# A change to a kernel

A Trainium2 kernel in raw Bass. Each change is traced through the code before it is run; then its result is given, and at the end why.

## The inputs

From the reference program:

~~~python
D_MODEL = 1024
BATCH = 1
SEQ = 256
DEPTH = 2
CHUNK = 64
N_MIXERS = 2
EPS = 1e-6
GDN_QK_HEADS = 8
GDN_V_HEADS = 16
GDN_HEAD_DIM = 128
GDN_QK_WIDTH = GDN_QK_HEADS * GDN_HEAD_DIM
GDN_V_WIDTH = GDN_V_HEADS * GDN_HEAD_DIM
GDN_CONV_CH = 2 * GDN_QK_WIDTH + GDN_V_WIDTH
GDN_IN_WIDTH = GDN_CONV_CH + GDN_V_WIDTH + 2 * GDN_V_HEADS
CONV_WIDTH = 4
FOX_HEADS = 16
FOX_HEAD_DIM = 64
FOX_WIDTH = FOX_HEADS * FOX_HEAD_DIM
FOX_IN_WIDTH = 4 * FOX_WIDTH + FOX_HEADS
Q_BLOCK = 128
N_LAYERS_A = (DEPTH + 1) // 2
N_LAYERS_B = DEPTH // 2
DEPTH_2 = 1
N_HEADS = 16
N_KV_HEADS = 2
GROUP = N_HEADS // N_KV_HEADS
HEAD_DIM = 64
WINDOW = 128
BLOCK = 128
ATTN_SCALE = 1.0 / math.sqrt(HEAD_DIM)
NEG_INF = -1e30
POOL_WINDOWS = (2, 4, 8, 16)
N_POOL_GROUPS = len(POOL_WINDOWS)
POOL_GROUP = 128
POOL_W = N_POOL_GROUPS * POOL_GROUP
Q_W = N_HEADS * HEAD_DIM
KV_W = N_KV_HEADS * HEAD_DIM
IN_W = Q_W + 2 * KV_W + POOL_W + 2 * D_MODEL
PEER_HEADS = 8
N_KEYS = 128
D_KEY = 256
def setup_inputs(seed=0):
    out = dict(first_inputs(seed))
    for name, value in second_inputs(seed + 1).items():
        if name != "x":
            out[name + "_2"] = value
    return out
def setup_inputs(seed=0):
    import zlib
    import numpy as np
    out = dict(_drawn_inputs(seed))
    spreads = {}
    factors = {'b_qn_w': 3.872, 'b_kn_w': 3.876, 'b_in_2': 2.671, 'attn_sinks_2': 6.22}
    for name, (base, spread) in spreads.items():
        noise = np.random.default_rng([zlib.crc32(name.encode()), seed]).standard_normal(out[name].shape)
        drawn = base * np.exp(spread * noise) if base else spread * noise
        out[name] = __import__('jax').numpy.asarray(drawn.astype(out[name].dtype))
    for name, factor in factors.items():
        out[name] = (out[name] * factor).astype(out[name].dtype)
    return out
~~~

## The kernel

This version passes the check below. Parts that the changes do not touch are left out, as marked.

~~~python
from contextlib import ExitStack
import concourse.bass as bass
from concourse import mybir
F32 = mybir.dt.float32
R32 = mybir.dt.float32r
U32 = mybir.dt.uint32
ALU = mybir.AluOpType
ACT = mybir.ActivationFunctionType
AX_X = mybir.AxisListType.X
P = 128
D = 1024
KC = D // P
S = 256
TT = S // P
TW = 256
NEG = -1.0e30
GQ = 8
GV = 16
GCONV = 4096
FH = 16
FD = 64
IN_BLOCKS = 30
# ... lines 23 to 29 stand in the diff
T_BOUT = T_BIN + 16
T_CIN = T_BOUT + 4
T_PUP = T_CIN + 15
# ... lines 33 to 36 left out
def program(nc, x, c, norm_w, ada_w, ada_b, a_w_in, a_conv_w, a_A_log, a_dt_bias, a_norm_w, a_w_out,
# ... lines 38 to 41 left out
    with ctx:
        def sb(name, shape, dt=F32):
            return ctx.enter_context(nc.sbuf_tensor(name, shape, dt))
        def sem(name):
            return ctx.enter_context(nc.semaphore(name))
        AR = sb("arena", [P, 32768])
# ... lines 48 to 53 left out
        CONDR = sb("cond_rows", [P, KC, P])
        def at(off, n, tensor=AR):
            return tensor[:, off:off + n]
        RAW = [at(0, 2048, RAW01), at(2048, 2048, RAW01), at(28672, 2048), at(30720, 2048)]
        RAW = [r.rearrange("p (k n) -> p k n", k=KC) for r in RAW]
        X = at(0, 2048).rearrange("p (a n) -> p a n", a=TT)
        GATE = at(2048, 2048).rearrange("p (l n) -> p l n", l=2)
        BLK = at(4096, 8192).rearrange("p (b t) -> p b t", t=S)
# ... lines 62 to 72 left out
        ones = small(128)
# ... lines 74 to 76 left out
        COLS = small(238)
# ... lines 78 to 85 left out
        MC = small(16)
        MC2 = small(2)
# ... lines 88 to 91 left out
        heads16 = small(3)
        eA = small(1)
# ... lines 94 to 98 left out
        pshare = small(768)
        NGT = pshare[:, 0:32].rearrange("p (c h) -> p c h", c=2)
        BT = pshare[:, 32:64].rearrange("p (c h) -> p c h", c=2)
        EGT = pshare[:, 64:80]
        NBE = pshare[:, 80:96]
        NM = pshare[:, 96:100].rearrange("p (g a) -> p g a", g=2)
        SUMS = pshare[:, 100:104].rearrange("p (g a) -> p g a", g=2)
        ESK = pshare[:, 104:108].rearrange("p (g a) -> p g a", g=2)
# ... lines 107 to 113 stand in the diff
        tile_done = sem("tile_done")
        bank_free = sem("bank_free")
        ada_free = sem("ada_free")
# ... lines 117 to 120 left out
        mod_T, mod_cols, mod_diag, gate_ready = (
            sem("mod_T"), sem("mod_cols"), sem("mod_diag"), sem("gate_ready"))
        x_ready = sem("x_ready")
        nt_ss, nt_ln, nt_rstd, nt_xn, nt_T, nt_h = (
            sem("nt_ss"), sem("nt_ln"), sem("nt_rstd"), sem("nt_xn"), sem("nt_T"), sem("nt_h"))
# ... lines 126 to 134 stand in the diff
            return [sem(f"{name}0"), sem(f"{name}1")]
        h_gb, h_row, h_eg, h_dta, h_dt, h_lt, h_xt, h_xm, h_xT, h_x0, h_vs, h_vT, h_bv, h_kd = (
            sem("h_gb"), sem("h_row"), sem("h_eg"), sem("h_dta"), sem("h_dt"), sem("h_lt"), sem("h_xt"),
            sem("h_xm"), sem("h_xT"), sem("h_x0"), sem("h_vs"), sem("h_vT"), sem("h_bv"), sem("h_kd"))
# ... lines 139 to 163 left out
        block = ctx.enter_context(nc.Block())
        def raw_slot(base, u):
            return (base + u) % 4
# ... lines 167 to 173 stand in the diff
            return 2 * n * stages * i + (2 * n * stage + n * (g + 1) + more)
        def tile_no(base, i, u):
            return 4 * i + (base - N_ADA + u + 1)
        def product_no(base, i, u):
            return tile_no(base, i, u) - (8 if base >= T_BIN else 0)
        def bank(base, u):
            return ps[(base - N_ADA + u) % 2]
        def conv_col(tap, b):
            return COLS[:, tap * 32 + b:tap * 32 + b + 1]
        CW, CN, CB, CP, CMX, CFF, CAN, CQN, CKN, CC = 0, 128, 144, 174, 178, 186, 194, 195, 196, 197
        CADA = 206
        VEC_ROWS = 110
        S1 = at(T0, 128)
# ... lines 187 to 201 left out
        BG = at(T0 + 10752, 512)
        TLY = AR[0:16, T0 + 9984:T0 + 10240]
        TLE = AR[0:16, T0 + 10240:T0 + 10496]
        TLL = AR[0:16, T0 + 10496:T0 + 10752]
# ... lines 206 to 217 left out
        LMASK = at(27648, 1024)
        nm1T = LMASK[:, 0:128]
        lvl = [LMASK[:, 128 * (j + 1):128 * (j + 2)] for j in range(6)]
# ... lines 221 to 226 stand in the diff
        aK, aVS = at(aq + 1536, 256), at(aq + 1792, 256)
        aVP = at(aq + 2048, 512).rearrange("p (a g n) -> p a g n", a=2, g=2)
        aNC = two(at(aq + 2560, 512))
# ... lines 230 to 281 left out
        @block.sync
        def _(sp):
            def load(base, i, u, w, col, rows=D):
                if base + u < N_ADA + 4:
                    sp.wait_ge(raw_free, 4 * i + (base + u + 1))
                else:
                    sp.wait_ge(lo_ready, 4 * i + (base + u - N_ADA - 3))
                k = rows // P
                src = w[:, bass.ds(col, TW)].rearrange("(k p) n -> p k n", p=P)
                sp.dma_start(RAW[raw_slot(base, u)][:, 0:k, :], src).then_inc(raw_in[raw_slot(base, u)], 16)
            def ada(u):
                load(0, 0, u, ada_w[0], TW * u)
            sp.sem_inc(raw_free, 4)
# ... lines 295 to 298 left out
            for src, n in vec_rows:
                dst = S2[r:r + n, :]
                if len(src.shape) == 3:
                    dst = dst.rearrange("r (q i) -> r q i", q=4)
                sp.dma_start(dst, src).then_inc(vec_in, 16)
                r += n
            for w in (b_qn_w, b_kn_w):
                for half in range(2):
                    sp.dma_start(S2[r:r + 1, half * FD:half * FD + FD], w).then_inc(vec_in, 16)
                r += 1
            sp.dma_start(S2[r:r + 8, :], c.rearrange("a (k p) -> (a k) p", p=P)).then_inc(vec_in, 16)
            sp.dma_start(S2[r + 8:r + 9, :], a_norm_w).then_inc(vec_in, 16)
            r += 9
            for l in range(2):
# ... lines 313 to 327 stand in the diff
            sp.dma_start(TWA, a_w_in[0, :, 6144:6176].rearrange("(k p) n -> p k n", p=P)).then_inc(rows_in, 16)
# ... lines 329 to 345 stand in the diff
            with sp.Fori(0, 4) as i:
                for u in range(4):
                    load(T_BIN, i, u, b_w_in[0], 4 * TW * i + TW * u)
            for u in range(4):
                load(T_BOUT, 0, u, b_w_out[0], TW * u)
            sp.wait_ge(x_ready, 2)
            sp.dma_start(FNW, first_final_w.unsqueeze(0).broadcast_to([P, D])).then_inc(fn_in, 16)
            with sp.Fori(0, 3) as i:
                for u in range(4):
                    load(T_CIN, i, u, w_in[0], 4 * TW * i + TW * u)
            sp.wait_ge(x_ready, 4)
            sp.dma_start(WG, w_pool_grp[0].rearrange("j c d -> c j d")).then_inc(wg_in, 16)
            for u in range(12, 15):
                load(T_CIN, 0, u, w_in[0], TW * u)
            for u in range(4):
                load(T_PUP, 0, u, w_pool_up[0], TW * u, rows=512)
# ... lines 362 to 365 left out
            def load_quads(u):
                sp.wait_ge(lo_ready, T_WQ + u - N_ADA - 3)
                slot = raw_slot(T_WQ, u)
                for q in range(4):
                    src = w_query[0, 256 * q:256 * q + 256, TW * u:TW * u + TW].rearrange("(k i) n -> i k n", i=32)
                    sp.dma_start(RAW[slot][32 * q:32 * q + 32, :, :], src).then_inc(raw_in[slot], 16)
# ... lines 372 to 377 left out
            sp.wait_ge(lo_ready, T_END - N_ADA)
            def load_experts(u, row):
                for q in range(4):
                    src = u_experts[0, row, 256 * q:256 * q + 256].rearrange("(a j) c -> j a c", j=32)
                    sp.dma_start(URAW[u][32 * q:32 * q + 32, :].rearrange("p (a c) -> p a c", a=4), src).then_inc(u_in[u], 16)
# ... lines 383 to 399 left out
        def _(pool):
# ... lines 401 to 451 left out
            for j in range(4):
                src = BLK[:, 10 + j, :]
                for m in range(j + 1):
# ... lines 455 to 458 left out
                    src = dst
# ... lines 460 to 466 left out
        def _(act):
            def exp_and_ln():
                act.preload_act_table_set("natural_log_exp_and_others")
            def hi(base, i, u, k=KC):
                slot = w_slot(base, u)
                act.wait_ge(raw_in[raw_slot(base, u)], raw_count(base, i, u))
                act.wait_ge(tile_done, tile_no(base, i, u))
                act.activation(WHI[:, slot, 0:k, :], RAW[raw_slot(base, u)][:, 0:k, :], ACT.Copy).then_inc(hi_ready, 1)
            def product(base, i, u):
                act.wait_ge(tile_done, tile_no(base, i, u) + 2)
            def split_half(r, half, src, k=KC):
                ks = slice(half * k // 2, (half + 1) * k // 2)
                act.activation(XHI[:, ks, :], src[:, ks, :], ACT.Copy).then_inc(xhi_ready, 1)
# ... lines 480 to 483 left out
            def statistics(r, eps):
# ... lines 485 to 488 left out
                act.activation(lnss, ss, ACT.Ln, scale=1.0 / D, bias=eps).then_inc(nt_ln, 1)
                act.wait_ge(nt_ln, r + 1)
                act.activation(rstd, lnss, ACT.Exp, scale=-0.5).then_inc(nt_rstd, 1)
            def norm(r, scale, shift, eps, used, split):
# ... lines 493 to 496 left out
                for k in range(KC):
                    if k % 2 == 0:
                        act.wait_ge(nt_T, 4 * tr + k // 2 + 1)
                    src = ps[2 + k // 2][:, (k % 2) * S:(k % 2) * S + S]
                    if shift is None:
                        ins = act.activation(H[:, k, :], src, ACT.Copy, scale=scale(k))
                    else:
                        ins = act.activation(H[:, k, :], src, ACT.Identity, scale=scale(k), bias=shift(k))
# ... lines 505 to 508 left out
                        split_half(split, k // (KC // 2), H)
            act.wait_ge(cols_ready, 1)
# ... lines 511 to 530 stand in the diff
            def convolve(i, n):
                hi(T_AIN, i, n + 2)
                product(T_AIN, i, n)
                act.activation(CR[n % 2], bank(T_AIN, n)[:, :], ACT.Copy).then_inc(bank_free, 1)
                act.wait_ge(bank_free, 4 * i + (n + 3))
                for b in range(2):
                    act.activation(CY[n % 2][:, b, :], CR[n % 2][:, b, :], ACT.Copy,
                                   scale=COLS[:, bass.ds(8 * i + (2 * n + b + 96), 1)]).then_inc(cv_y, 1)
# ... lines 539 to 546 left out
            for u in range(8):
                if u < 7:
                    hi(T_AIN + 16, 0, u + 2)
# ... lines 550 to 557 stand in the diff
                act.activation(SQ[g][:, 256:512], BLK[:, bass.ds(j + 8, 1), :], ACT.Square).then_inc(g_sq, 1)
            def norms_a(i, more=True):
                for g in range(2):
                    act.wait_ge(g_norm, 4 * i + (2 * g + 2))
                    act.wait_ge(g_sum, 2 * i + (g + 1))
                    act.activation(RN[g], ps[6 + g][:, :], ACT.Ln, bias=eps6).then_inc(g_ln, 1)
                    if more:
                        squares_a(2 * i + (g + 2), g)
                for g in range(2):
                    act.wait_ge(g_ln, 2 * i + (g + 3))
                    act.activation(RN[g], RN[g], ACT.Exp, scale=-0.5).then_inc(g_rn, 1)
# ... lines 569 to 571 left out
            with act.Fori(0, GQ // 2 - 1) as i:
                norms_a(i)
            norms_a(GQ // 2 - 1, False)
            def values(j):
                for g in range(2):
                    act.activation(VS[g], BLK[:, bass.ds(2 * j + (16 + g), 1), :], ACT.Copy).then_inc(h_vs, 1)
            def heads(i, more=True):
                for g in range(2):
                    act.wait_ge(h_row, nth(i, g))
                    act.activation(QD[g], ps[3 + 2 * g][:, 128:256], ACT.Exp).then_inc(h_eg, 1)
                act.wait_ge(g_k0, i + 1)
                act.activation(K0, ps[6][:, 0:128], ACT.Copy).then_inc(g_k0s, 1)
                for g in range(2):
                    act.wait_ge(h_dta, nth(i, g))
                    for cc in range(2):
                        act.activation(two(DT[g])[:, cc, :], two(DT[g])[:, cc, :], ACT.Exp,
                                       bias=NGT[:, cc, bass.ds(2 * i + g, 1)]).then_inc(h_dt, 1)
                for g in range(2):
                    act.wait_ge(h_vT, nth(i, g))
                    for cc in range(2):
                        act.activation(two(BV[g])[:, cc, :], ps[2 + 2 * g][:, cc * 128:cc * 128 + 128], ACT.Copy,
                                       scale=BT[:, cc, bass.ds(2 * i + g, 1)]).then_inc(h_bv, 1)
                act.wait_ge(g_k0s, i + 1)
                for g in range(2):
                    act.wait_ge(h_dt, nth(i, g, 2))
                    act.activation(KD[g], K0, ACT.Copy, scale=two(DT[g])[:, 0, 127:128]).then_inc(h_kd, 1)
# ... lines 598 to 659 left out
            def attention(i, it0, layer_b, more=True):
                if layer_b and more:
                    squares(i + 1)
                for g in range(2):
# ... lines 664 to 668 left out
                    if not layer_b:
                        act.activation(ESK[:, g, :], NM[:, g, :], ACT.Exp,
                                       bias=sink[:, bass.ds(2 * i + (2 * it0 - 16 + g), 1)]).then_inc(a_sk, 1)
# ... lines 672 to 688 left out
            def project(u0, i, u, func):
                hi(T_CIN + u0, i, u + 1, k=kof(T_CIN + u0 + u + 1) if u0 + u + 1 == 15 else KC)
                product(T_CIN + u0, i, u)
                for b in range(2):
                    blk = 8 * i + (2 * (u0 + u) + b)
                    ins = act.activation(BLK[:, bass.ds(blk, 1), :], bank(T_CIN + u0, u)[:, b * S:b * S + S], func,
                                         bias=COLS[:, bass.ds(blk + CB, 1)])
# ... lines 696 to 713 left out
            for j in range(4):
                act.activation(PO[:, j, :], ps[4 + j // 2][:, (j % 2) * S:(j % 2) * S + S], ACT.Copy,
                               scale=COLS[:, CP + j:CP + j + 1]).then_inc(c_pos, 1)
# ... lines 717 to 801 left out
        def _(v):
            def lo(base, i, u, k=KC):
                slot = w_slot(base, u)
                v.wait_ge(hi_ready, tile_no(base, i, u))
                v.tensor_tensor(WLO[:, slot, 0:k, :], RAW[raw_slot(base, u)][:, 0:k, :],
                                WHI[:, slot, 0:k, :].bitcast(F32), ALU.subtract).then_inc(lo_ready, 1)
# ... lines 808 to 825 left out
            def residual(base, u, l):
                product(base, 0, u)
                cols = slice((u % 4) * TW, (u % 4) * TW + TW)
                if l is not None:
                    v.wait_ge(res_m, pieces[0])
                    r3 = two(RES)
                    v.tensor_tensor(r3, two(bank(base, u)[:, :]), bcast(GATE[:, l, cols], 2), ALU.mult).then_inc(bank_free, 1)
                    v.wait_ge(bank_free, product_no(base, 0, u) + 2)
                    v.tensor_tensor(X[:, :, cols], X[:, :, cols], r3, ALU.add).then_inc(res_m, 1)
                else:
                    v.tensor_tensor(X[:, :, cols], X[:, :, cols], two(bank(base, u)[:, :]), ALU.add).then_inc(bank_free, 1)
# ... lines 837 to 842 left out
            v.sem_inc(ada_free, 2)
# ... lines 844 to 846 left out
            v.tensor_copy(CONDR[:, :, :], condT.unsqueeze(2).broadcast_to([P, KC, P])).then_inc(cond_ready, 1)
            v.wait_ge(x_in, 16)
            v.sem_inc(x_ready, 1)
            norm(0)
            def modulation(l, shift, scale, n):
                bias = COLS[:, CADA + 16 * l:CADA + 16 * l + 16]
                v.tensor_tensor(NSH[:, l, :], shift, bias[:, 0:8], ALU.add).then_inc(mod_cols, 1)
                v.scalar_tensor_tensor(NSC[:, l, :], scale, 1.0, bias[:, 8:16], ALU.add, ALU.add).then_inc(mod_cols, 1)
                v.wait_ge(mod_cols, n + 2)
                v.tensor_tensor(NSC[:, l, :], NSC[:, l, :], COLS[:, CN + 8 * l:CN + 8 * l + 8], ALU.mult).then_inc(mod_cols, 1)
            for n in range(8):
                v.wait_ge(raw_free, 4 + n + 1)
                if n:
                    v.wait_ge(mod_diag, n)
                v.tensor_tensor(DIAG, two(ps[n % 2][:, 0:TW]), bcast(ident, 2), ALU.mult).then_inc(ada_free, 1)
                v.wait_ge(ada_free, n + 3)
                v.tensor_reduce(MC[:, 2 * n:2 * n + 2], DIAG, AX_X, ALU.add).then_inc(mod_diag, 1)
            v.wait_ge(mod_diag, 8)
            v.wait_ge(cols_ready, 1)
            modulation(0, MC[:, 0:8], MC[:, 8:16], 0)
            split_x(0, H)
# ... lines 868 to 877 stand in the diff
            v.wait_ge(mod_cols, 4)
# ... lines 879 to 894 stand in the diff
                    v.wait_ge(cv_y, 8 * i + 2 * u + 2)
                    for n, (tap, b) in enumerate(((2, 0), (2, 1), (1, 0), (1, 1), (0, 0), (0, 1))):
# ... lines 897 to 899 left out
                        v.scalar_tensor_tensor(CY[u % 2][:, b, sh:S], CR[u % 2][:, b, 0:S - sh],
                                               COLS[:, bass.ds(8 * i + (2 * u + b + 32 * tap), 1)],
                                               CY[u % 2][:, b, sh:S], ALU.mult, ALU.add).then_inc(cv_acc, 1)
# ... lines 903 to 912 stand in the diff
            v.sem_inc(g_norm, 4)
            with v.Fori(0, GQ // 2) as i:
# ... lines 915 to 919 left out
            v.wait_ge(g_norm, 4 + 2 * GQ)
            def begin(j):
                v.tensor_scalar(QT.unsqueeze(1), BLK[:, bass.ds(j, 1), :], 1.0, None, ALU.mult).then_inc(g_qk, 1)
                v.tensor_scalar(KT.unsqueeze(1), BLK[:, bass.ds(j + 8, 1), :], 1.0, None, ALU.mult).then_inc(g_qk, 1)
                for g in range(2):
                    v.tensor_scalar(GBh[g], BG, ident[:, bass.ds(2 * j + g, 1)], None, ALU.mult).then_inc(h_gb, 1)
            def heads(i, more=True):
                for g in range(2):
                    v.wait_ge(h_eg, nth(i, g))
                    v.wait_ge(h_out, nth(i, g))
                    v.tensor_tensor(two(DT[g]), two(ps[3 + 2 * g][:, 0:256]), bcast(negu, 2), ALU.add).then_inc(h_dta, 1)
# ... lines 931 to 938 left out
                v.wait_ge(g_qk, 2 * i + 2)
# ... lines 940 to 949 left out
                    v.tensor_tensor(xt, two(LT[g]), bcast(nm1T, 2), ALU.mult).then_inc(h_xm, 1)
                for g in range(2):
# ... lines 952 to 965 stand in the diff
                    for g in range(2):
                        v.wait_ge(h_p, nth(i, g, 1, j, 6))
# ... lines 968 to 973 left out
                for g in range(2):
                    v.wait_ge(h_s3, nth(i, g, 1, 2, 4))
                    v.wait_ge(h_bv, nth(i, g, 2))
                    v.scalar_tensor_tensor(R1[g], ps[3 + 2 * g][:, 0:128], NBE[:, bass.ds(2 * i + g, 1)],
                                           BV[g][:, 128:256], ALU.mult, ALU.add).then_inc(h_og, 1)
# ... lines 979 to 984 left out
                for g in range(2):
                    v.wait_ge(h_og, nth(i, g, 1, 1, 2))
                    zb = ZB[:, bass.ds(2 * i + g, 1), :]
# ... lines 988 to 997 stand in the diff
                for u in range(4):
                    lo(T_AOUT + 4 * kh, 0, u + 1)
            v.wait_ge(tile_done, 32 + 2)
            v.wait_ge(gate_ready, 2)
            for t in range(TT):
                for h in range(2):
                    v.tensor_tensor(RES, ps[2 + 2 * t + h][:, :], GATE[:, 0, h * 512:h * 512 + 512], ALU.mult).then_inc(aout_T, 1)
                    v.wait_ge(aout_T, 2 * t + h + 1)
                    v.tensor_tensor(X[:, t, h * 512:h * 512 + 512], X[:, t, h * 512:h * 512 + 512], RES, ALU.add).then_inc(res_m, 1)
                    v.wait_ge(res_m, 2 * t + h + 1)
# ... lines 1008 to 1015 stand in the diff
            v.wait_ge(tail_T, 2)
            v.tensor_scalar(fY, ps[2][0:16, 0:256], heads16[0:16, 2:3], None, ALU.add).then_inc(b_y, 1)
# ... lines 1018 to 1022 left out
            for cc in range(2):
                v.tensor_tensor_scan(NCB[0:16, cc * 128:cc * 128 + 128], ones[0:16, :], fL[:, cc * 128:cc * 128 + 128],
                                     0.0 if cc == 0 else NCB[0:16, 127:128], ALU.mult, ALU.add).then_inc(b_y, 1)
# ... lines 1026 to 1044 left out
            def attention(i, it0, layer_b, more=True):
# ... lines 1046 to 1056 left out
                for g in range(2):
# ... lines 1058 to 1060 left out
                    else:
                        v.wait_ge(a_sk, nth(i, g, more=2 * (it0 - 8)))
                        v.tensor_tensor(SUMS[:, g, :], SUMS[:, g, :], ESK[:, g, :], ALU.add).then_inc(a_sm, 1)
# ... lines 1064 to 1295 left out
        def _(pe):
            mm = pe.matmul
            x_round = [0]
            def x_halves(kk, k=KC):
                if kk % (k // 2) == 0:
                    pe.wait_ge(x_split, 2 * x_round[0] + kk // (k // 2) + 1)
            def columns_tile(base, i, u, k=KC):
                slot = w_slot(base, u)
                pe.wait_ge(lo_ready, tile_no(base, i, u))
# ... lines 1305 to 1314 left out
            def tokens_tile(base, i, u):
                slot = w_slot(base, u)
                pe.wait_ge(lo_ready, tile_no(base, i, u))
                pe.wait_ge(bank_free, product_no(base, i, u))
                o = bank(base, u)
                for t in range(TT):
                    for kk in range(KC):
                        if t == 0:
                            x_halves(kk)
                        for n, (xx, w) in enumerate(((XHI, WHI), (XLO, WHI), (XHI, WLO))):
                            ins = mm(o[:, t * TW:t * TW + TW], xx[:, kk, t * P:t * P + P], w[:, slot, kk, :],
                                     start=(kk == 0 and n == 0), stop=(kk == KC - 1 and n == 2))
                ins.then_inc(tile_done, 1)
            def norm(r):
                pe.wait_ge(nt_xn, 2 * (r if r < 2 else r - 1) + 2)
                for k in range(KC):
                    for t in range(TT):
                        ins = pe.transpose(ps[2 + k // 2][:, (k % 2) * S + t * P:(k % 2) * S + t * P + P],
                                           XN[:, t, k * P:k * P + P], ident)
                    if k % 2:
# ... lines 1335 to 1342 stand in the diff
            with pe.Fori(0, 2) as i:
                for u in range(4):
                    pe.wait_ge(raw_in[u], 16 * i + 16)
                    pe.wait_ge(ada_free, 4 * i + (u + 1))
                    for kk in range(KC):
# ... lines 1348 to 1360 stand in the diff
            for j in range(2):
                for kk in range(KC):
                    ins = mm(ps[2][0:16, j * 256:j * 256 + 256], TWA[:, kk, 16 * j:16 * j + 16], H[:, kk, :],
                             start=(kk == 0), stop=(kk == KC - 1))
            ins.then_inc(tail_T, 1)
            x_round[0] = 0
# ... lines 1367 to 1383 stand in the diff
                B_ = [ps[3], ps[5]]
                for g in range(2):
                    pe.wait_ge(h_gb, nth(i, g))
                    pe.wait_ge(h_oln, nth(i, g))
                    mm(B_[g][:, :], ones, GBh[g], start=True, stop=True).then_inc(h_row, 1)
                pe.wait_ge(g_qk, 2 * i + 2)
                for cc in range(2):
                    kc = KT[:, cc * 128:cc * 128 + 128]
                    mm(ps[7][:, cc * 128:cc * 128 + 128], kc, kc, start=True, stop=True)
                    ins = mm(ps[7][:, 256 + cc * 128:384 + cc * 128], kc, QT[:, cc * 128:cc * 128 + 128], start=True, stop=True)
                ins.then_inc(g_kk, 1)
                pe.transpose(ps[6][:, 0:128], KT[:, 0:128], ident).then_inc(g_k0, 1)
                for g in range(2):
                    pe.wait_ge(h_vs, nth(i, g))
# ... lines 1398 to 1410 stand in the diff
                    pe.wait_ge(h_xt, nth(i, g))
                    for cc in range(2):
                        ins = pe.transpose(A_[g][:, cc * 128:cc * 128 + 128], XX[g][:, 256 + cc * 128:384 + cc * 128], ident)
                    ins.then_inc(h_xT, 1)
                for j in range(6):
                    for g in range(2):
# ... lines 1417 to 1420 left out
                        for cc in range(2):
                            ins = mm(A_[g][:, cc * 128:cc * 128 + 128], LT[g][:, cc * 128:cc * 128 + 128],
# ... lines 1423 to 1433 left out
                for g in range(2):
                    pe.wait_ge(h_xx, nth(i, g, 1, 5, 6))
                    mm(A_[g][:, 0:128], XX[g][:, 256:384], BV[g][:, 0:128], start=True, stop=True).then_inc(h_s3, 1)
                for g in range(2):
                    pe.wait_ge(h_c3, nth(i, g, 1, 0, 3))
                    pe.wait_ge(h_kd, nth(i, g))
                    mm(A_[g][:, 128:256], KD[g], VN[g][:, 0:128], start=True, stop=True).then_inc(h_s3, 1)
                for g in range(2):
                    pe.wait_ge(h_c3, nth(i, g, 1, 1, 3))
                    mm(B_[g][:, 0:128], KT[:, 128:256], S1h[g], start=True, stop=True).then_inc(h_s3, 1)
                for g in range(2):
                    pe.wait_ge(h_og, nth(i, g, 1, 0, 2))
                    mm(B_[g][:, 128:256], XX[g][:, 384:512], R1[g], start=True, stop=True).then_inc(h_s3, 1)
                for g in range(2):
# ... lines 1448 to 1452 left out
                    mm(A_[g][:, 128:256], VN[g][:, 128:256], AT[g][:, 128:256], start=False, stop=True).then_inc(h_o, 1)
                for g in range(2):
                    pe.wait_ge(h_sq, nth(i, g))
                    mm(B_[g][:, 0:256], ones, SQo[g], start=True, stop=True).then_inc(h_oss, 1)
            for kh in range(2):
                x_round[0] = 1 + kh
                if kh == 0:
                    pe.wait_ge(h_orn, GV)
                for u in range(4):
                    slot = w_slot(T_AOUT, u)
                    pe.wait_ge(lo_ready, tile_no(T_AOUT + 4 * kh, 0, u))
                    for t in range(TT):
                        o = ps[2 + 2 * t + u // 2][:, (u % 2) * TW:(u % 2) * TW + TW]
                        for kk in range(KC):
                            if t == 0:
                                x_halves(kk)
                            for n, (xx, w) in enumerate(((XHI, WHI), (XLO, WHI), (XHI, WLO))):
                                ins = mm(o, xx[:, kk, t * P:t * P + P], w[:, slot, kk, :],
# ... lines 1471 to 1477 stand in the diff
                    columns_tile(T_BIN, i, u)
            for kk in range(KC):
                ins = mm(ps[2][0:16, 0:256], TWB[:, kk, :], H[:, kk, :], start=(kk == 0), stop=(kk == KC - 1))
            ins.then_inc(tail_T, 1)
            pe.wait_ge(b_y, 5)
            def squares(j, first=False):
                pe.wait_ge(a_sq, 2 * j + 2)
                mm(ps[0][:, :], bd64, aSQ, start=True, stop=True).then_inc(a_ss, 1)
# ... lines 1486 to 1659 left out
~~~

## The check

Each version is built for the chip and then run in the instruction-level simulator with its race detector on. The run must end, and the outputs must be finite and agree with the reference within bounds. A version can fail by a data race, a semaphore race, a deadlock, NaN or inf, wrong values, a read of memory that it has not written, or a refusal by the build. The simulator fills memory that was never written with NaN and refuses most reads of bytes that still belong to an earlier tile. The race detector takes semaphore waits and drains, with what follows from them, as order. Queue order serves between TensorE's matmuls and transposes, except in the row-tile case below; on another engine it does not order a compute instruction's write after an earlier compute instruction's read, whatever the distance. It also counts as data races, when nothing orders them, two engines on one PSUM bank and 32-partition quadrant, reads included; two matmuls from different row tiles of one tiling mode into one bank and quadrant; and two Pool instructions in which different Q7 cores both read or both write the same 16 partitions, the cores being counted from each operand's start partition. A wait on an engine's compute instruction covers its earlier compute instructions. Most reads of SBUF or PSUM bytes last written under another tensor's name are refused, padding included.

## Change 1, to the kernel above

~~~diff
--- before.py
+++ after.py
@@ -23,7 +23,7 @@
 PH = 8
 TK = 16
 NK = 128
-N_ADA = 12
+N_ADA = 8
 T_AIN = N_ADA
 T_AOUT = T_AIN + 24
 T_BIN = T_AOUT + 8
@@ -107,7 +107,8 @@
         RC = pshare[:, 108:112].rearrange("p (g a) -> p g a", g=2)
         HKT = pshare.rearrange("p (a t) -> p a t", a=3)
         ps = [ctx.enter_context(nc.psum_tensor(f"ps{b}", [P, 512], F32)) for b in range(8)]
-        x_in, conv_in, vec_in, rows_in = sem("x_in"), sem("conv_in"), sem("vec_in"), sem("rows_in")
+        x_in, vec_in, rows_in, bias_in = sem("x_in"), sem("vec_in"), sem("rows_in"), sem("bias_in")
+        gate_in = sem("gate_in")
         raw_in = [sem(f"raw_in{s}") for s in range(4)]
         raw_free = sem("raw_free")
         hi_ready, lo_ready = sem("hi_ready"), sem("lo_ready")
@@ -126,9 +127,8 @@
         xhi_ready, x_split = sem("xhi_ready"), sem("x_split")
         out_done = sem("out_done")
         cv_y, cv_acc, cv_out = sem("cv_y"), sem("cv_acc"), sem("cv_out")
-        tail_T, tail_sig, tail_y, tail_e, tail_l, tail_g, tail_scan, tail_tr, tail_col, tail_eg, tail_nbe = (
-            sem("tail_T"), sem("tail_sig"), sem("tail_y"), sem("tail_e"), sem("tail_l"), sem("tail_g"),
-            sem("tail_scan"), sem("tail_tr"), sem("tail_col"), sem("tail_eg"), sem("tail_nbe"))
+        tail_T, tail_act, tail_dve, tail_tr, tail_nbe = (
+            sem("tail_T"), sem("tail_act"), sem("tail_dve"), sem("tail_tr"), sem("tail_nbe"))
         g_sq, g_sum, g_ln, g_rn, g_norm, g_qk, g_kk, g_k0, g_k0s, g_kks = (
             sem("g_sq"), sem("g_sum"), sem("g_ln"), sem("g_rn"), sem("g_norm"), sem("g_qk"), sem("g_kk"), sem("g_k0"), sem("g_k0s"), sem("g_kks"))
         def pair(name):
@@ -167,7 +167,8 @@
         def raw_count(base, i, u):
             n = base + u
             quads = 48 * ((n - T_WQ) // 4 + 1) if n >= T_WQ else 0
-            return 16 * i + (16 * (n // 4 + 1) + (16 * GQ if n >= T_AOUT and n % 4 >= 2 else 0) + quads)
+            gates = (0, 0, 32 + 16 * GQ, 32)[n % 4] if n >= T_AOUT else 0
+            return 16 * i + (16 * (n // 4 + 1) + gates + quads)
         def w_slot(base, u):
             return (base - N_ADA + u) % 2
         def nth(i, g, n=1, stage=0, stages=1, more=0):
@@ -221,6 +222,7 @@
         negu = temp(128)
         strict = temp(128)
         DIAG = two(at(26624, 256))
+        GATEW = [at(4096 + 2048 * u, 2048).rearrange("p (k n) -> p k n", k=KC) for u in range(4)]
         aq = T0 + 4096
         aSQ, aRN = at(aq, 512), at(aq + 512, 512)
         aQ = two(at(aq + 1024, 512))
@@ -313,15 +315,12 @@
                 sp.dma_start(S2[r:r + 16, :], ada_b[l, 0:2 * D].rearrange("(k p) -> k p", p=P)).then_inc(vec_in, 16)
                 r += 16
             assert r == VEC_ROWS
-            sp.dma_start(S1, a_conv_w.rearrange("a i (b p) -> (a i b) p", p=P)).then_inc(conv_in, 16)
+            sp.dma_start(S1, a_conv_w.rearrange("a i (b p) -> (a i b) p", p=P)).then_inc(vec_in, 16)
             sp.dma_start(X, x.rearrange("b (a p) n -> p (b a) n", p=P)).then_inc(x_in, 16)
             ada(2)
             ada(3)
-            with sp.Fori(0, 2) as i:
-                for u in range(4):
-                    load(4, i, u, ada_w[0], 4 * TW * i + TW * (u + 4))
-            for l in range(2):
-                sp.dma_start(GATE[:, l, :], ada_b[l:l + 1, 2 * D:3 * D].broadcast_to([P, D])).then_inc(rows_in, 16)
+            for u in range(4):
+                load(4, 0, u, ada_w[0], TW * (u + 4))
             sp.dma_start(rowf, attn_sinks).then_inc(rows_in, 16)
             for j, v in enumerate((a_A_log, a_dt_bias, b_f_bias)):
                 sp.dma_start(heads16[0:16, j:j + 1], v.rearrange("a h -> h a")).then_inc(rows_in, 16)
@@ -329,17 +328,29 @@
             sp.dma_start(TWB, b_w_in[0, :, 4096:4112].rearrange("(k p) n -> p k n", p=P)).then_inc(rows_in, 16)
             for u in range(4):
                 load(T_AIN, 0, u, a_w_in[0], TW * u)
+            for l in range(2):
+                sp.dma_start(GATE[:, l, :], ada_b[l:l + 1, 2 * D:3 * D].broadcast_to([P, D])).then_inc(bias_in, 16)
             with sp.Fori(0, 5) as i:
                 for u in range(4):
                     load(T_AIN + 4, i, u, a_w_in[0], 4 * TW * i + TW * (u + 4))
             for u in range(2):
                 load(T_AOUT, 0, u, a_w_out[0, 0:D, :], TW * u)
-            sp.wait_ge(lo_ready, T_AOUT - N_ADA)
+            for u in range(4):
+                if u < 2:
+                    sp.wait_ge(lo_ready, T_AOUT - N_ADA - 1 + u)
+                else:
+                    sp.wait_ge(raw_free, 4 + N_ADA + u - 1)
+                src = ada_w[0][:, 2 * D + TW * u:2 * D + TW * u + TW]
+                sp.dma_start(RAW[2 + u % 2], src.rearrange("(k p) n -> p k n", p=P)).then_inc(raw_in[2 + u % 2], 16)
             with sp.Fori(0, GQ) as i:
-                sp.wait_ge(raw_free, i + (4 + N_ADA))
+                sp.wait_ge(raw_free, i + (8 + N_ADA))
                 sp.dma_start(RAW[2], ada_w[1][:, bass.ds(TW * i, TW)].rearrange("(k p) n -> p k n", p=P)).then_inc(raw_in[2], 16)
-                sp.dma_start(RAW[3][:, :, 0:P], ada_w[1][:, bass.ds(P * i + 2 * D, P)].rearrange("(k p) n -> p k n", p=P)).then_inc(raw_in[3], 16)
-            sp.wait_ge(raw_free, 4 + N_ADA + GQ)
+            sp.wait_ge(raw_free, 8 + N_ADA + GQ)
+            sp.wait_ge(g_qk, 2 * GQ)
+            sp.wait_ge(h_vs, GV)
+            for u in range(4):
+                src = ada_w[1][:, 2 * D + TW * u:2 * D + TW * u + TW]
+                sp.dma_start(GATEW[u], src.rearrange("(k p) n -> p k n", p=P)).then_inc(gate_in, 16)
             for kh in range(2):
                 for u in range(2 if kh == 0 else 0, 4):
                     load(T_AOUT + 4 * kh, 0, u, a_w_out[0, kh * D:(kh + 1) * D, :], TW * u)
@@ -511,20 +522,20 @@
             act.activation(condT, COLS[:, CC:CC + 8], ACT.Silu).then_inc(cond_ready, 1)
             exp_and_ln()
             norm(0, lambda k: NSC[:, 0, k:k + 1], lambda k: NSH[:, 0, k:k + 1], eps6, 0, 0)
-            act.wait_ge(rows_in, 16 * 8)
+            act.wait_ge(rows_in, 16 * 6)
             act.activation(eA[0:16, :], heads16[0:16, 0:1], ACT.Exp)
             hi(T_AIN, 0, 0)
             hi(T_AIN, 0, 1)
             act.wait_ge(masks_a, 1)
             act.wait_ge(tail_T, 1)
-            act.activation(BG[0:16, 256:512], ps[2][0:16, 0:256], ACT.Sigmoid).then_inc(tail_sig, 1)
+            act.activation(BG[0:16, 256:512], ps[2][0:16, 0:256], ACT.Sigmoid).then_inc(tail_act, 1)
             exp_and_ln()
-            act.wait_ge(tail_y, 1)
-            act.activation(TLL, TLY, ACT.Abs).then_inc(tail_e, 1)
-            act.wait_ge(tail_e, 1)
-            act.activation(TLE, TLL, ACT.Exp, scale=-1.0).then_inc(tail_e, 1)
-            act.wait_ge(tail_e, 2)
-            act.activation(TLL, TLE, ACT.Ln, bias=ones[0:16, 0:1]).then_inc(tail_l, 1)
+            act.wait_ge(tail_dve, 1)
+            act.activation(TLL, TLY, ACT.Abs).then_inc(tail_act, 1)
+            act.wait_ge(tail_act, 2)
+            act.activation(TLE, TLL, ACT.Exp, scale=-1.0).then_inc(tail_act, 1)
+            act.wait_ge(tail_act, 3)
+            act.activation(TLL, TLE, ACT.Ln, bias=ones[0:16, 0:1]).then_inc(tail_act, 1)
             def silu(i, n):
                 act.wait_ge(cv_acc, 24 * i + (6 * n + 6))
                 act.activation(BLK[:, bass.ds(8 * i + 2 * n, 2), :], CY[n % 2], ACT.Silu).then_inc(cv_out, 1)
@@ -550,8 +561,8 @@
                 product(T_AIN + 16, 0, u)
                 act.activation(ZB[:, 2 * u:2 * u + 2, :], bank(T_AIN, u)[:, :], ACT.Silu).then_inc(bank_free, 1)
             exp_and_ln()
-            act.wait_ge(tail_col, 2)
-            act.activation(EGT, NGT[:, 1, :], ACT.Exp, scale=-1.0).then_inc(tail_eg, 1)
+            act.wait_ge(tail_dve, 7)
+            act.activation(EGT, NGT[:, 1, :], ACT.Exp, scale=-1.0).then_inc(tail_act, 1)
             act.wait_ge(cv_out, 16)
             def squares_a(j, g):
                 act.activation(SQ[g][:, 0:256], BLK[:, bass.ds(j, 1), :], ACT.Square).then_inc(g_sq, 1)
@@ -868,10 +879,11 @@
             lo(T_AIN, 0, 0)
             lo(T_AIN, 0, 1)
             v.wait_ge(mod_T, 1)
-            v.wait_ge(rows_in, 16 * 8)
-            for h in range(2):
-                v.tensor_tensor(GATE[:, 0, 512 * h:512 * h + 512], GATE[:, 0, 512 * h:512 * h + 512], ps[6 + h][:, :],
-                                ALU.add).then_inc(gate_ready, 1)
+            v.wait_ge(rows_in, 16 * 6)
+            def gates(l, banks):
+                for h in range(2):
+                    v.tensor_tensor(GATE[:, l, 512 * h:512 * h + 512], GATE[:, l, 512 * h:512 * h + 512], banks[h][:, :],
+                                    ALU.add).then_inc(gate_ready, 1)
             v.tensor_copy(sink, ps[5][:, 0:16])
             v.tensor_scalar(nsink, ps[5][:, 0:16], -1.0, None, ALU.mult)
             v.memset(qn2, 0.0).then_inc(mod_cols, 1)
@@ -879,16 +891,16 @@
             for g in range(2):
                 rows = slice(64 * g, 64 * g + 64)
                 v.tensor_scalar(qn2[rows, g:g + 1], COLS[rows, CQN:CQN + 1], FD ** -0.5, None, ALU.mult)
-            v.wait_ge(tail_sig, 1)
-            v.tensor_scalar(TLY, ps[2][0:16, 256:512], heads16[0:16, 1:2], None, ALU.add).then_inc(tail_y, 1)
-            v.wait_ge(tail_l, 1)
-            v.scalar_tensor_tensor(TLE, TLY, 0.0, TLL, ALU.max, ALU.add).then_inc(tail_g, 1)
-            v.wait_ge(tail_g, 1)
-            v.tensor_scalar(TLY, TLE, eA[0:16, 0:1], -1.0, ALU.mult, ALU.mult).then_inc(tail_g, 1)
-            v.wait_ge(tail_g, 2)
+            v.wait_ge(tail_act, 1)
+            v.tensor_scalar(TLY, ps[2][0:16, 256:512], heads16[0:16, 1:2], None, ALU.add).then_inc(tail_dve, 1)
+            v.wait_ge(tail_act, 4)
+            v.scalar_tensor_tensor(TLE, TLY, 0.0, TLL, ALU.max, ALU.add).then_inc(tail_dve, 1)
+            v.wait_ge(tail_dve, 2)
+            v.tensor_scalar(TLY, TLE, eA[0:16, 0:1], -1.0, ALU.mult, ALU.mult).then_inc(tail_dve, 1)
+            v.wait_ge(tail_dve, 3)
             for cc in range(2):
                 v.tensor_tensor_scan(BG[0:16, cc * 128:cc * 128 + 128], ones[0:16, :], TLY[:, cc * 128:cc * 128 + 128],
-                                     0.0, ALU.mult, ALU.add).then_inc(tail_scan, 1)
+                                     0.0, ALU.mult, ALU.add).then_inc(tail_dve, 1)
             with v.Fori(0, 4) as i:
                 for u in range(4):
                     lo(T_AIN, i, u + 2)
@@ -903,10 +915,10 @@
             for u in range(7):
                 lo(T_AIN + 16, 0, u + 2)
             v.wait_ge(tail_tr, 1)
-            v.tensor_scalar(pshare[:, 0:32], ps[3][:, 0:32], -1.0, None, ALU.mult).then_inc(tail_col, 1)
-            v.tensor_copy(pshare[:, 32:64], ps[3][:, 32:64]).then_inc(tail_col, 1)
-            v.wait_ge(tail_col, 2)
-            v.wait_ge(tail_eg, 1)
+            v.tensor_scalar(pshare[:, 0:32], ps[3][:, 0:32], -1.0, None, ALU.mult).then_inc(tail_dve, 1)
+            v.tensor_copy(pshare[:, 32:64], ps[3][:, 32:64]).then_inc(tail_dve, 1)
+            v.wait_ge(tail_dve, 7)
+            v.wait_ge(tail_act, 5)
             v.scalar_tensor_tensor(NBE, BT[:, 1, :], -1.0, EGT, ALU.mult, ALU.mult).then_inc(tail_nbe, 1)
             v.wait_ge(masks_a, 1)
             v.wait_ge(tail_nbe, 1)
@@ -952,14 +964,12 @@
                     v.wait_ge(h_xm, nth(i, g, 1, 2, 3))
                     xt = two(XX[g][:, 256:512])
                     v.tensor_tensor(xt, xt, bcast(ident, 2), ALU.add).then_inc(h_xt, 1)
-                v.wait_ge(raw_free, i + (4 + N_ADA + 1))
+                v.wait_ge(raw_free, i + (8 + N_ADA + 1))
                 v.tensor_tensor(DIAG, two(ps[0][:, 0:TW]), bcast(ident, 2), ALU.mult).then_inc(ada_free, 1)
-                v.wait_ge(ada_free, 2 * i + 11)
+                v.wait_ge(ada_free, i + 11)
                 v.tensor_reduce(MC2, DIAG, AX_X, ALU.add).then_inc(mod_diag, 1)
-                v.wait_ge(mod_diag, i + 9)
-                v.tensor_scalar(MC[:, bass.ds(2 * i, 2)], MC2, 1.0, None, ALU.mult)
-                part = GATE[:, 1, bass.ds(P * i, P)]
-                v.tensor_tensor(part, part, ps[1][:, 0:P], ALU.add).then_inc(ada_free, 1)
+                v.wait_ge(mod_diag, 2 * i + 9)
+                v.tensor_scalar(MC[:, bass.ds(2 * i, 2)], MC2, 1.0, None, ALU.mult).then_inc(mod_diag, 1)
                 for g in range(2):
                     v.wait_ge(h_x0, nth(i, g))
                 for j in range(6):
@@ -988,10 +998,13 @@
                     v.tensor_tensor(zb, OS[g].unsqueeze(1), zb, ALU.mult).then_inc(h_out, 1)
             v.sem_inc(h_out, 2)
             begin(0)
+            v.wait_ge(bias_in, 32)
+            v.wait_ge(raw_free, 8 + N_ADA)
+            gates(0, ps[0:2])
             with v.Fori(0, GQ - 1) as i:
                 heads(i)
             heads(GQ - 1, False)
-            v.wait_ge(ada_free, 10 + 2 * GQ)
+            v.wait_ge(mod_diag, 8 + 2 * GQ)
             modulation(1, MC[:, 0:8], MC[:, 8:16], 4)
             for kh in range(2):
                 split_x(1 + kh, ZB[:, 8 * kh:8 * kh + 8, :])
@@ -1008,8 +1021,12 @@
             v.sem_inc(x_ready, 1)
             norm(1)
             split_x(3, H)
-            with v.Fori(0, 4) as i:
-                for u in range(4):
+            for u in range(4):
+                lo(T_BIN, 0, u + 1)
+            v.wait_ge(raw_free, 8 + N_ADA + GQ + 4)
+            gates(1, ps[6:8])
+            with v.Fori(0, 3) as i:
+                for u in range(4, 8):
                     lo(T_BIN, i, u + 1)
             v.memset(NCB, 0.0)
             v.memset(at(aq + 2048, 512), 0.0)
@@ -1335,8 +1352,7 @@
                         ins.then_inc(nt_T, 1)
             pe.sem_inc(tile_done, 2)
             pe.wait_ge(const_ready, 1)
-            pe.wait_ge(conv_in, 16)
-            pe.wait_ge(vec_in, 16 * 14)
+            pe.wait_ge(vec_in, 16 * 15)
             pe.transpose(ps[2][:, 0:128], S1, ident)
             pe.transpose(ps[2][:, 128:128 + VEC_ROWS], S2[0:VEC_ROWS, :], ident[0:VEC_ROWS, 0:VEC_ROWS]).then_inc(cols_T, 1)
             pe.wait_ge(cond_ready, 2)
@@ -1348,13 +1364,7 @@
                         ins = mm(ps[u % 2][:, 0:TW], CONDR[:, kk, :], RAW[u][:, kk, :], start=(kk == 0), stop=(kk == KC - 1))
                     ins.then_inc(raw_free, 1)
             norm(0)
-            for u in range(4):
-                pe.wait_ge(raw_in[u], 48)
-                for kk in range(KC):
-                    ins = mm(ps[6 + u // 2][:, (u % 2) * TW:(u % 2) * TW + TW], CONDR[:, kk, :], RAW[u][:, kk, :],
-                             start=(kk == 0), stop=(kk == KC - 1))
-                ins.then_inc(raw_free, 1)
-            pe.wait_ge(rows_in, 16 * 8)
+            pe.wait_ge(rows_in, 16 * 6)
             pe.wait_ge(ada_free, 10)
             pe.wait_ge(nt_h, KC)
             mm(ps[5][:, 0:16], ones[0:1, :], rowf, start=True, stop=True).then_inc(mod_T, 1)
@@ -1367,17 +1377,24 @@
             with pe.Fori(0, 6) as i:
                 for u in range(4):
                     columns_tile(T_AIN, i, u)
-            pe.wait_ge(tail_sig, 1)
-            pe.wait_ge(tail_scan, 2)
+            pe.wait_ge(tail_act, 1)
+            pe.wait_ge(tail_dve, 5)
             for j in range(4):
                 ins = pe.transpose(ps[3][:, 16 * j:16 * j + 16], BG[0:16, j * 128:j * 128 + 128], ident[0:16, 0:16])
             ins.then_inc(tail_tr, 1)
             pe.wait_ge(bank_free, 2 + T_AOUT - N_ADA)
-            with pe.Fori(0, GQ // 2) as i:
+            def gate_rows(w, bank, u):
+                for kk in range(KC):
+                    ins = mm(bank[:, (u % 2) * TW:(u % 2) * TW + TW], CONDR[:, kk, :], w[:, kk, :],
+                             start=(kk == 0), stop=(kk == KC - 1))
+                ins.then_inc(raw_free, 1)
+            for i in range(GQ // 2):
                 for g in range(2):
                     pe.wait_ge(g_sq, 4 * i + (2 * g + 2))
                     pe.wait_ge(g_ln, 2 * i + (g + 1))
                     mm(ps[6 + g][:, :], ones, SQ[g], start=True, stop=True).then_inc(g_sum, 1)
+                pe.wait_ge(raw_in[2 + i % 2], 16 * (T_AOUT // 4 + 1 + i // 2))
+                gate_rows(RAW[2 + i % 2], ps[i // 2], i)
             pe.wait_ge(tail_nbe, 1)
             with pe.Fori(0, GQ) as i:
                 A_ = [ps[2], ps[4]]
@@ -1398,13 +1415,11 @@
                     for cc in range(2):
                         ins = pe.transpose(A_[g][:, cc * 128:cc * 128 + 128], VS[g][:, cc * 128:cc * 128 + 128], ident)
                     ins.then_inc(h_vT, 1)
-                pe.wait_ge(raw_in[2], 16 * i + 16 * ((T_AOUT - 2) // 4 + 2))
-                pe.wait_ge(raw_in[3], 16 * i + 16 * ((T_AOUT - 1) // 4 + 2))
-                pe.wait_ge(ada_free, 2 * i + 10)
+                pe.wait_ge(raw_in[2], 16 * i + 16 * (T_AOUT // 4 + 3))
+                pe.wait_ge(ada_free, i + 10)
+                pe.wait_ge(gate_ready, 2)
                 for kk in range(KC):
-                    mm(ps[0][:, 0:TW], CONDR[:, kk, :], RAW[2][:, kk, :], start=(kk == 0), stop=(kk == KC - 1))
-                for kk in range(KC):
-                    ins = mm(ps[1][:, 0:P], CONDR[:, kk, :], RAW[3][:, kk, 0:P], start=(kk == 0), stop=(kk == KC - 1))
+                    ins = mm(ps[0][:, 0:TW], CONDR[:, kk, :], RAW[2][:, kk, :], start=(kk == 0), stop=(kk == KC - 1))
                 ins.then_inc(raw_free, 1)
                 for g in range(2):
                     pe.wait_ge(h_bv, nth(i, g, 2))
@@ -1471,7 +1486,11 @@
                                          start=(kh == 0 and u % 2 == 0 and kk == 0 and n == 0),
                                          stop=(kh == 1 and kk == KC - 1 and n == 2), skip_group_check=True)
                     ins.then_inc(tile_done, 1)
+            pe.wait_ge(gate_in, 64)
+            for u in range(3):
+                gate_rows(GATEW[u], ps[6 + u // 2], u)
             norm(1)
+            gate_rows(GATEW[3], ps[7], 3)
             x_round[0] = 3
             with pe.Fori(0, 4) as i:
                 for u in range(4):
~~~

### Trace

1. The diff, hunk by hunk.
 - N_ADA goes 12→8, so T_AIN=8, T_AOUT=32, T_BIN=40.
 - Semaphores: conv_in goes; bias_in and gate_in come; eleven tail semaphores become five.
 - raw_count: new extras for slots 2 and 3.
 - GATEW: four 2048-word views at arena 4096..12288.
 - sp: conv rows count on vec_in; the third ada round goes; the GATE bias moves to bias_in; layer-0 gate columns go through RAW[2], RAW[3]; head loop loads RAW[2] only; layer-1 gate columns go to GATEW.
 - act: rows_in 6, tail_act, tail_dve.
 - v: gates(l, banks), tail counts, head loop without the gate part, gates(0) before heads, gates(1) inside the T_BIN splitting.
 - pe: vec_in 15; the first gate matmuls go; gate_rows into ps[0], ps[1] during the norms and into ps[6], ps[7] around norm(1).

2. DMA totals. rows_in keeps rowf, three heads16 columns, TWA, TWB: six, matching `16 * 6` on act, v and pe. vec_in was 14 and gains one; the wait is for the complete 15. bias_in has two DMAs and the wait is 32. All are full totals, as the Trainium skill's DMA page requires for "data landed".

3. raw_free by hand. sp adds 4 and the ada loop adds 8, giving 12. `load(4, 0, u)` waits 5..8, the release of tiles 0..3. T_AIN u=0..3 satisfies base+u<12 and waits 9..12, the release of tiles 4..7. T_AIN+4 u=0 waits lo_ready 12-8-3=1, the split of tile 8. The pe gates then give 13..16, the heads 17..24, the GATEW rows 25..28.

4. Is RAW[2] or RAW[3] overwritten early? The gate u=0 load waits lo_ready 23, which covers tile 30, the last one in slot 2; u=1 waits 24, tile 31. u=2 waits raw_free 4+8+2-1=13 (gate 0 consumed), u=3 waits 14. The head loop waits i+16: trip 0 after all four gates, trip 1 at 17 after head 0, trip 7 at 23. Then sp waits 24 before T_AOUT u=2. Each reuse is ordered.

5. raw_in counts. Slot 2 holds tiles 2,6,…,30: 8 loads, 128. Gates make 144 and 160; pe waits 16*(9+i//2) = 144, 160. Heads wait 16i+176: 176 first, 288 last. Tile 34 makes 304; raw_count gives 144+32+128=304. Slot 3: 128, 144, 160, then tile 35 makes 176; raw_count gives 144+32. Slots 0 and 1 have no extras. Exact.

6. Does the gate matmul meet another user of ps[0] or ps[1]? pe has waited `bank_free` 2+24=26, so every T_AIN product is read. u=0,1 fill halves of ps[0], u=2,3 of ps[1]. The Trainium skill's PSUM page says a first matmul clears the bank's bits but not its data, and each half's group is finished before the next begins, so the first half's sums stay. v waits raw_free 16 before reading both banks, and pe waits `gate_ready` 2 before head 0 writes ps[0]. No bank is shared at once.

7. Does that new wait close a cycle? Head 0 on pe first needs h_gb and g_qk, both from begin(0), which v issues before gates(0). gates(0) needs bias_in, queued early on sp, and raw_free 16. That needs pe's norm loop, whose gate 2 needs sp, which needs gate 0 only. act needs g_sum, which pe issues before each trip's gate. Every step has a finished predecessor.

8. ada_free and mod_diag. Before heads they stand at 10 and 8. Trip 0: DIAG makes ada_free 11 (wait 11), the reduce makes mod_diag 9 (wait 9), the copy to MC makes 10. Trip 1: pe waits ada_free 11, DIAG makes 12, the reduce makes 11 (wait 11). Trip 7 ends at mod_diag 24, matching 8+2*GQ. Could trip 1's reduce overwrite MC2 while trip 0's copy still reads it? The wait on ada_free 12 is for a later v instruction than that copy and covers it. DIAG's rewrite follows the mod_diag wait of the prior trip.

9. Tail counts. tail_act: sigmoid 1, Abs 2, Exp 3, Ln 4, EGT 5. Waits are 1 (v, pe), 2, 3, 4, 5, at the matching places. tail_dve: TLY 1, TLE 2, TLY 3, scans 4 and 5, NGT 6, BT 7. Waits are 1 on act, 2 and 3 on v, 5 on pe, 7 on act and v. Each semaphore has one incrementing engine in strict order, so no other increment can meet a wait.

10. GATEW overlays BLK exactly: 32 blocks of 256 words, q 0..7, k 8..15, v 16..31. Are readers still active? sp waits g_qk 16 (eight begins, two each, v) and h_vs 16 (eight values, two each, act). These are the last printed reads of BLK in layer A; both engines' earlier norm and square accesses are covered. The next printed BLK writers are T_BIN products on act, after tile_done of column tiles that pe issues after all gate_rows. Definitions of H, XN and ZB are left out, so an overlap there cannot be settled from print. A fit exists: a T0 of 16384 ends BG at 27648, LMASK's start, leaving 12288..16384 outside GATEW.

11. Does loading GATEW before T_AOUT stall? raw_free 24 is already reached only after pe has met the last head's g_qk and h_vs waits, so the two added waits delay nothing. pe's gate_in 64 counts all four DMAs.

12. ps[6] and ps[7] around norm(1). T_AOUT uses ps[2]..ps[5], norm also ps[2]..ps[5]. The latest older readers were K0's copy on act and v's reads of ps[7]; pe has since waited h_kd, the h_xt chain and h_orn, all later than those reads. Later pe writers follow T_BIN tiles 5 and up, whose lo comes after gates(1) on v.

13. Does v's early lo loop block? lo of T_BIN+4 needs hi, which needs tile_done for T_BIN tiles 0..2; pe runs gate row 3 before those and needs only gate_in. Tiles 1..4 then 5..16 (trip 0: 5..8, trip 2: 13..16) equal the old set. CONDR stays its own tensor; the FNW load comes after T_BOUT loads whose lo_ready wait is past gates(1), so it cannot overtake gate_rows.

14. GATE[:, 1] is written by gates(1) and read in residual after product waits on tile_done, which follow later v splits. GATE[:, 0] is read after gate_ready 2. Column order: 2D+TW*u into half u%2 of bank u//2 matches `512 * h`. Values agree.

15. Forecast. No printed line yields a fault. The riskiest new access is the GATEW DMA over BLK, closed by `sp.wait_ge(g_qk, 2 * GQ)` and `sp.wait_ge(h_vs, GV)`; the remaining doubt is the unprinted arena layout during norm(1). The version should pass.

Verdict before the run: it passes the check (chance of passing: 88 in 100).

### Result

The version passed the check. It also gave the right result on a Trainium2 chip.

## Why change 1 passed

A near version deadlocked:

~~~text
DeadlockException: Deadlock detected!
simulate(): machine quiescent with 10 timeline(s) still parked — deadlock:
  Core 0: ACT waits for SP, SP waits for PE, PE waits for ACT.
  The program has branches, so an instruction said to be still to come may never run.
  Core 0: ACT is stuck at I-948 (EventSemaphore, just before kernel.py:484): raw_in0 (Sem105) is 144 and must be >= 160. SP I-154 (DMACopy, kernel.py:295) would add 16, but SP is stuck at it; 16 more instructions would add to it.
[cut]
~~~

From that version to this one (the hunks that bear on the fault; 2 others are left out):

~~~diff
--- before.py
+++ after.py
@@ -168,5 +168,5 @@
             n = base + u
             quads = 48 * ((n - T_WQ) // 4 + 1) if n >= T_WQ else 0
-            gates = 16 * (1 + (GQ if n % 4 == 2 else 0)) if n >= T_AOUT else 0
+            gates = (0, 0, 32 + 16 * GQ, 32)[n % 4] if n >= T_AOUT else 0
             return 16 * i + (16 * (n // 4 + 1) + gates + quads)
         def w_slot(base, u):
@@ -287,6 +287,4 @@
                 if base + u < N_ADA + 4:
                     sp.wait_ge(raw_free, 4 * i + (base + u + 1))
-                elif T_AOUT <= base + u < T_AOUT + 4:
-                    sp.wait_ge(raw_free, N_ADA + 4 + u + 1)
                 else:
                     sp.wait_ge(lo_ready, 4 * i + (base + u - N_ADA - 3))
@@ -336,10 +334,13 @@
                 for u in range(4):
                     load(T_AIN + 4, i, u, a_w_in[0], 4 * TW * i + TW * (u + 4))
-            for u in range(4):
-                sp.wait_ge(lo_ready, T_AOUT - N_ADA - 3 + u)
-                src = ada_w[0][:, 2 * D + TW * u:2 * D + TW * u + TW]
-                sp.dma_start(RAW[u], src.rearrange("(k p) n -> p k n", p=P)).then_inc(raw_in[u], 16)
             for u in range(2):
                 load(T_AOUT, 0, u, a_w_out[0, 0:D, :], TW * u)
+            for u in range(4):
+                if u < 2:
+                    sp.wait_ge(lo_ready, T_AOUT - N_ADA - 1 + u)
+                else:
+                    sp.wait_ge(raw_free, 4 + N_ADA + u - 1)
+                src = ada_w[0][:, 2 * D + TW * u:2 * D + TW * u + TW]
+                sp.dma_start(RAW[2 + u % 2], src.rearrange("(k p) n -> p k n", p=P)).then_inc(raw_in[2 + u % 2], 16)
             with sp.Fori(0, GQ) as i:
                 sp.wait_ge(raw_free, i + (8 + N_ADA))
~~~

The weakest place is where the layer-0 gate columns join the weight stream. In act's last T_AIN loop, at u=6, `hi(T_AIN + 16, 0, u + 2)` splits tile 32, the first T_AOUT tile. That precedes act's last products and squares, which PE's gate matmuls need through `pe.wait_ge(bank_free, 2 + T_AOUT - N_ADA)` (26) and g_sq. Tile 32's load therefore must not depend on a gate matmul.

This version issues `load(T_AOUT, 0, u, ...)` for u=0,1 first, waiting only on lo_ready 21 and 22. The gate columns pass through RAW[2] and RAW[3] alone; their first two DMAs wait on lo_ready 23 and 24.

The near version put gate columns in all four slots and loaded tile 32 only after raw_free 13. The count is 12 before the first gate matmul. Its raw_count for tile 32 is 144 + 16 = 160. The message shows act at raw_in0 144, below 160: eight loads plus gate 0. It names ACT, SP and PE in a ring. SP is stuck at the DMA that would bring raw_in0 to 160, which is tile 32's load, and by the printed lines that load waits for raw_free 13. PE's unmet wait is likely bank_free 26; the message names neither semaphore. The deciding rule, that queued instructions wait in order and the ring never opens, follows from the code and the message.

The trace in hindsight. The forecast was right. Step 7 carried the deadlock question but followed only the new gate_ready wait; it and step 13 never traced act's `hi` of tile 32 during the last T_AIN tiles, the ring that stopped the near version. Steps 4 and 5 give part of the counts that close it: lo_ready 23 and 24, raw_free 13, and no extras for slots 0 and 1. The wait of tile 32's own load, lo_ready 21, is not among them. No step's conclusion is false here, but step 10 calls the T_BIN products printed writers of BLK, and those lines are left out. Step 10 rests on left-out lines for the eight begins, the T_BIN writers and a guessed T0; steps 12 and 13 rest on them for later users of ps[6], ps[7] and FNW. The pass settles the arena doubt for the simulator, and the chip run gave the right result.

To carry over. When extra loads are inserted into a rotating buffer, find the consumer that prefetches past the insertion point, and check that its tile's load does not wait on work that the consumer itself must release.
